# A change to a kernel

A Trainium2 kernel in raw Bass. Each change is traced through the code before it is run; then its result is given, and at the end why.

## The inputs

From the reference program:

~~~python
D_MODEL = 1024
BATCH = 1
SEQ = 1024
DEPTH = 2
CHUNK = 64
N_MIXERS = 2
N_SB_LAYERS = (DEPTH + 1) // 2
N_CV_LAYERS = DEPTH // 2
SB_HEADS = 16
SB_HEAD_DIM = D_MODEL // SB_HEADS
Q_BLOCK = 128
CONV_WIDTH = 31
N_EXPERTS = 16
N_GROUPS = 4
EXPERTS_PER_GROUP = N_EXPERTS // N_GROUPS
TOP_K = 2
D_EXPERT = 512
EXPERT_BLOCK = 256
NORM_EPS = 1e-6
kernel_name = "hybrid_stickbreak_conformer_groupmoe"
_drawn_inputs = setup_inputs
def setup_inputs(seed: int = 0) -> dict:
    key = jax.random.key(seed)
    ks = jax.random.split(key, 24)
    D, F, E = D_MODEL, D_EXPERT, N_EXPERTS
    nrm = lambda k, shape, s: jax.random.normal(k, shape, jnp.float32) * s
    return {
        "x": nrm(ks[0], (BATCH, SEQ, D), 1.0),
        "c": nrm(ks[1], (BATCH, D), 1.0),
        "norm1_g": 1.0 + nrm(ks[2], (DEPTH, D), 0.02),
        "norm2_g": 1.0 + nrm(ks[3], (DEPTH, D), 0.02),
        "w_ada": nrm(ks[4], (DEPTH, D, 6 * D), 0.5 * D ** -0.5),
        "b_ada": nrm(ks[5], (DEPTH, 6 * D), 0.02),
        "sb_w_qkv": nrm(ks[6], (N_SB_LAYERS, D, 3 * D), D ** -0.5),
        "sb_w_o": nrm(ks[7], (N_SB_LAYERS, D, D), D ** -0.5),
        "cv_w_in": nrm(ks[8], (N_CV_LAYERS, D, 2 * D), D ** -0.5),
        "cv_b_in": nrm(ks[9], (N_CV_LAYERS, 2 * D), 0.02),
        "cv_w_dw": nrm(ks[10], (N_CV_LAYERS, CONV_WIDTH, D), CONV_WIDTH ** -0.5),
        "cv_b_dw": nrm(ks[11], (N_CV_LAYERS, D), 0.02),
        "cv_ln_g": 1.0 + nrm(ks[12], (N_CV_LAYERS, D), 0.02),
        "cv_ln_b": nrm(ks[13], (N_CV_LAYERS, D), 0.02),
        "cv_w_out": nrm(ks[14], (N_CV_LAYERS, D, D), D ** -0.5),
        "cv_b_out": nrm(ks[15], (N_CV_LAYERS, D), 0.02),
        "w_router": nrm(ks[16], (D, E), D ** -0.5),
        "b_router": nrm(ks[17], (E,), 0.01),
        "moe_w_gate": nrm(ks[18], (DEPTH, E, D, F), D ** -0.5),
        "moe_w_up": nrm(ks[19], (DEPTH, E, D, F), D ** -0.5),
        "moe_w_down": nrm(ks[20], (DEPTH, E, F, D), F ** -0.5),
        "final_g": 1.0 + nrm(ks[21], (D,), 0.02),
    }
def setup_inputs(seed=0):
    import zlib
    import numpy as np
    out = dict(_drawn_inputs(seed))
    spreads = {}
    factors = {'cv_b_in': 4.233,
     'cv_b_dw': 3.283,
     'cv_ln_g': 3.633,
     'cv_ln_b': 4.353,
     'cv_b_out': 3.555,
     'final_g': 2.75}
    for name, (base, spread) in spreads.items():
        noise = np.random.default_rng([zlib.crc32(name.encode()), seed]).standard_normal(out[name].shape)
        drawn = base * np.exp(spread * noise) if base else spread * noise
        out[name] = __import__('jax').numpy.asarray(drawn.astype(out[name].dtype))
    for name, factor in factors.items():
        out[name] = (out[name] * factor).astype(out[name].dtype)
    return out
~~~

## The kernel

This version passes the check below. Parts that the changes do not touch are left out, as marked.

~~~python
from contextlib import ExitStack
import concourse.bass as bass
from concourse import mybir
P = 128
T, D, F, E = 1024, 1024, 512, 16
HEADS, HD = 16, 64
TT, DC = T // P, D // P
GROUPS, EPG = 4, 4
CW = 31
EPS = 1e-6
PIECE = DC * 512
ADA = 12
FIRST_ADA = 4
# ... lines 14 to 21 left out
PARTS = 4
# ... lines 23 to 25 left out
WIDTH = (P * FIRST, T - P * FIRST)
# ... lines 27 to 37 left out
def trunk(nc, x, c_col, b_ada, final_g, vec_cols, b_out, b_router, w_router, w_ada, w_qkv, w_o, w_in, w_out,
# ... lines 39 to 43 left out
    h_dram = [nc.dram_tensor(f"h_rows{l}", (T, D), f32, kind="Internal").ap() for l in range(2)]
    y_dram = [nc.dram_tensor(f"expert_rows{l}", (MAXBLK * UNIT, D), f32, kind="Internal").ap() for l in range(2)]
    ctx = ExitStack()
    with ctx:
        def sb(name, shape, dt=f32):
            return ctx.enter_context(nc.sbuf_tensor(name, shape, dt))
        def sem(name):
            return ctx.enter_context(nc.semaphore(name))
        xq = sb("xq", [P, TT, DC, P])
        kv = sb("kv", [P, 4 * PIECE])
        hT = sb("hT", [P, DC, T])
        ring = sb("ring", [P, 3, PIECE])
# ... lines 56 to 64 left out
        modc = sb("modc", [P, 6, 2, DC])
# ... lines 66 to 88 left out
        vslot = [kv[:, (2 + u) * PIECE:(3 + u) * PIECE] for u in range(2)]
        bias = oT[:, :, :].rearrange("p c t -> p (c t)").rearrange("p (u n) -> p u n", u=2)
        ada_first = [ring[:, 2, :], ring[:, 0, :], ring[:, 1, :], vslot[0]]
# ... lines 92 to 94 left out
        kT = kv[:, 0:2 * PIECE].rearrange("p (c t) -> p c t", c=DC)
        vt = kv[:, 2 * PIECE:4 * PIECE].rearrange("p (s f) -> p s f", s=TT)
        beta, omega, prob = hT[:, 0:2, :], hT[:, 2:4, :], hT[:, 4:6, :]
        probT = [hT[:, 6:8, :], ring[:, 2, D:3 * D].rearrange("p (u t) -> p u t", u=2)]
        oTs = [oT[:, :, :], bcA[:, :].rearrange("p (c t) -> p c t", c=DC)]
        UW = T + CW - 1
        u_all = kv[:, 0:DC * UW].rearrange("p (c t) -> p c t", c=DC)
        o_ = DC * UW
        xt = [kv[:, o_:o_ + FIRST * D].rearrange("p (t d) -> p t d", t=FIRST),
              ring[:, 1, 0:TILES[1] * D].rearrange("p (t d) -> p t d", t=TILES[1])]
        b_gated = ring[:, 1, 3 * D:4 * D]
# ... lines 106 to 116 left out
        hflat = hT[:, :, :].rearrange("p c t -> p (c t)")
# ... lines 118 to 123 left out
        spare = kv[:, 3 * PIECE:4 * PIECE]
        wset = [[ring[:, 0, :], ring[:, 1, :]], [kv[:, 0:PIECE], kv[:, PIECE:2 * PIECE]],
                [hflat[:, DC * P * 4:DC * P * 8], spare]]
        wdown = [[ring[:, 2, D * f:D * (f + 1)] for f in range(QUARTERS)],
                 [kv[:, 2 * PIECE + D * f:2 * PIECE + D * (f + 1)] for f in range(QUARTERS)],
# ... lines 129 to 137 left out
            spare[:, n * P:n * P + E * (TT + 1)].rearrange("p (e t) -> p e t", t=TT + 1) for n in (24, 26, 28))
        ps = ctx.enter_context(nc.psum_tensor("ps", [P, 8 * 512], f32))
        def bank(b, n=1):
            return ps[:, 512 * b:512 * (b + n)]
        const_made, quarters_made = sem("const_made"), sem("quarters_made")
        x_loaded, cols_loaded = [sem(f"x_loaded{h}") for h in range(2)], sem("cols_loaded")
# ... lines 144 to 149 stand in the diff
        bias_zeroed, ada_step, ada_summed, ada_reduced, row_kept = (
            sem("bias_zeroed"), sem("ada_step"), sem("ada_summed"), sem("ada_reduced"), sem("row_kept"))
        bc_loaded, gate_loaded, modc_loaded, modc_made = (sem("bc_loaded"), sem("gate_loaded"), sem("modc_loaded"),
                                                          sem("modc_made"))
        root_done = sem("root_done")
        sq_done, h_made, h_turned, h_kept, h_kept2 = (sem("sq_done"), sem("h_made"), sem("h_turned"), sem("h_kept"),
                                                      sem("h_kept2"))
        h_stored = [sem(f"h_stored{b}") for b in range(4)]
        at_loaded = [sem(f"at_loaded{k}") for k in range(3)]
        proj_done, proj_kept = sem("proj_done"), sem("proj_kept")
        z_done, sig_done, omega_done, scanned = sem("z_done"), sem("sig_done"), sem("omega_done"), sem("scanned")
        prob_made, prob_turned, probT_kept, av_done = (sem("prob_made"), sem("prob_turned"), sem("probT_kept"),
                                                       sem("av_done"))
        oT_kept, wo_done, wo_scaled, x_again, x_made = (sem("oT_kept"), sem("wo_done"), sem("wo_scaled"),
                                                        sem("x_again"), sem("x_made"))
        cv_loaded = [sem(f"cv_loaded{k}") for k in range(3)]
        values_done, gates_done, usig_done, u_done, conv_done = (
            sem("values_done"), sem("gates_done"), sem("usig_done"), sem("u_done"), sem("conv_done"))
        conv_turned, conv_kept, diag_made, taps_summed, taps_kept = (
            sem("conv_turned"), sem("conv_kept"), sem("diag_made"), sem("taps_summed"), sem("taps_kept"))
        ln_root, ln_scaled, bn_made, normed, turned_back, ln_done = (
            sem("ln_root"), sem("ln_scaled"), sem("bn_made"), sem("normed"), sem("turned_back"),
            sem("ln_done"))
        x_biased, shift_loaded = sem("x_biased"), [sem(f"shift_loaded{u}") for u in range(2)]
        out_done, out_kept, out_read, out_used = sem("out_done"), sem("out_kept"), sem("out_read"), sem("out_used")
        both = lambda name: [sem(f"{name}{l}") for l in range(2)]
# ... lines 176 to 178 left out
        bounds_made, table_summed, table_made = both("bounds_made"), both("table_summed"), both("table_made")
        w_loaded = [[sem(f"w_loaded{s}{k}") for k in range(3)] for s in range(3)]
        warmed, idx_made, idx_next = sem("warmed"), both("idx_made"), both("idx_next")
        x_gathered = [[sem(f"x_gathered{l}{u}") for u in range(2)] for l in range(2)]
        x_turned, x_scaled, xT_kept = both("x_turned"), both("x_scaled"), both("xT_kept")
# ... lines 184 to 190 stand in the diff
        final_made, out_stored = sem("final_made"), [sem(f"out_stored{b}") for b in range(2)]
        block = ctx.enter_context(nc.Block())
        MOD = [(0, 0, 1, 2), (0, 3, 4, 5), (1, 0, 1, 2), (1, 3, 4, 5), (0, 3, 4, 5), (1, 3, 4, 5)]
        def set_of(e):
            return e % 3 if e < E - 1 else 1
        def pieces_before(l, e):
            return l * sum(set_of(o) == set_of(e) for o in range(E)) + sum(set_of(o) == set_of(e) for o in range(e))
        def qk_bank(n):
            return 0 if n % 2 else 6
# ... lines 200 to 209 left out
        def turn_bank(n, t):
            return (2, 4, 2, 4, 2, 0, 2, 0)[t] if n == 3 else (0, 2, 0, 2, 4, 2, 4, 2)[t] if n == 0 else 0 if (n, t) == (2, TT - 1) else 2 * (t % 2)
        def turned_there(n, t):
            return max([k for k in range(t) if turn_bank(n, k) == turn_bank(n, t)], default=-1)
# ... lines 214 to 236 left out
        def reduced_after(cc):
            return sum(cc >= after for after in GROUP_AFTER)
# ... lines 239 to 248 left out
        def _(sp):
            sp.dma_start(cols[:, :], vec_cols).then_inc(cols_loaded, 16)
            sp.dma_start(wr[:, :, :], w_router).then_inc(cols_loaded, 16)
            sp.dma_start(brt[:, :], b_router.partition_broadcast(P)).then_inc(cols_loaded, 16)
            def load_x(h):
                tiles = slice(TT // 2 * h, TT // 2 * (h + 1))
                sp.dma_start(xq[:, tiles, :, :].rearrange("p t c j -> p t (c j)"),
# ... lines 256 to 271 stand in the diff
                if 2 <= j <= 4:
                    with sp.Fori(*((1, 4), (4, 7), (7, REST_ADA // 2))[j - 2]) as i:
                        for u in range(2):
                            sp.wait_ge(ada_summed, 2 * i + u - 1)
                            sp.dma_start(vslot[u], w_ada[ds(2 * i + u + FIRST_ADA, 1)].rearrange("a p n -> (a p) n")
                                         ).then_inc(ada_loaded[u], 16)
            for l in range(2):
                sp.wait_ge(stored[l], 16)
            def part(ap, q):
                return ap[:, PIECE // PARTS * q:PIECE // PARTS * (q + 1)]
            def load_gate_up(s, k, src):
                for q in range(PARTS):
# ... lines 284 to 320 left out
            sp.wait_ge(h_turned, 2 * TT)
# ... lines 322 to 340 left out
            for j in range(10):
# ... lines 342 to 351 left out
                for q in range(PARTS):
                    sp.dma_start(part(ring[:, j % 3, :], q), part(src, q)).then_inc(cv_loaded[j % 3], 16)
# ... lines 354 to 373 left out
        def _(pool):
# ... lines 375 to 403 left out
            def load_modc(n):
                l, shift, scale, gate = MOD[n]
                with nc.allow_non_contiguous_dma("a vector by its chunks, to columns"):
                    for k, j in enumerate((shift, scale)):
                        if n >= 4:
                            for q in range(QUARTERS):
                                pool.dma_start(modc[UNIT * q:UNIT * (q + 1), n, k, :],
                                               mod_quarter(l, j, q)).then_inc(modc_loaded, 16)
                        else:
                            pool.dma_start(modc[:, n, k, :], mod_col(l, j)).then_inc(modc_loaded, 16)
# ... lines 414 to 424 left out
            def store_rows(g):
                pool.wait_ge(row_kept, g + 1)
                for k in range(4):
                    m = FIRST_ADA + 4 * g + k
                    pool.dma_start(mod_dram[512 * m:512 * (m + 1)].unsqueeze(0), ada_out[32 * k:32 * k + 1, g % 2, :]
                                   ).then_inc(row_stored[g % 2], 16)
            for n in range(REST_ADA):
                if n >= 2:
                    pool.wait_ge(ada_summed, n - 1)
                pool.dma_start(bias[0:1, n % 2, :], b_ada[:, 512 * (FIRST_ADA + n):512 * (FIRST_ADA + n + 1)]
# ... lines 435 to 443 left out
            for qb in range(TT):
# ... lines 445 to 447 left out
                if qb in (3, 4):
                    if qb == 3:
                        pool.wait_ge(zeros_made, 1)
                    pool.dma_start(y_dram[qb - 3][MINBLK * E * UNIT:, :].rearrange("(b p) d -> p b d", p=P),
                                   ring[:, 2, 0:D].unsqueeze(1).to_broadcast([P, (MAXBLK - MINBLK * E) * UNIT // P, D])).then_inc(
                                       stored[qb - 3], 16)
            def moe(l):
# ... lines 455 to 481 left out
                pool.wait_ge(rows_stored[l], 1)
                for t in range(TT):
                    if t >= 4:
                        pool.wait_ge(x_added[l], t - 3)
                    for k in range(2):
# ... lines 487 to 493 stand in the diff
            pool.wait_ge(x_made, 2 * TT)
            store_h(1, TT - 1)
            load_gate_quarters(0, 5)
            moe(0)
            load_gate(1, 2)
            def make_taps(n):
                c = SUMMED[n][1]
                shape = [P, QUARTERS * TAP_SETS, 32]
                nc.gpsimd.tensor_tensor(tap_set.rearrange("p (s m) -> p s m", m=32),
                                        fold.unsqueeze(1).to_broadcast(shape),
                                        w_tap[:, 32 * c:32 * c + 32].unsqueeze(2).to_broadcast(shape),
                                        ALU.mult).then_inc(diag_made, 1)
# ... lines 506 to 520 left out
        def _(act):
# ... lines 522 to 525 left out
            def square(n, t):
                if n == 1:
                    spare_row = ring[:, 2, 3 * D:4 * D] if t < TT - 1 else bcB[:, :]
# ... lines 529 to 536 left out
            def norm_keep(n, t):
                act.wait_ge(h_turned, TT * n + t + 1)
                for c in range(4):
                    ins = nc.scalar.activation(hT[:, c, t * P:(t + 1) * P],
                                               bank(turn_bank(n, t))[:, c * P:(c + 1) * P], ACT.Identity,
                                               bias=modc[:, n, 0, c:c + 1], scale=modc[:, n, 1, c:c + 1])
                ins.then_inc(h_kept, 1)
# ... lines 544 to 546 left out
            def keep_rows(g):
                if g >= 2:
                    act.wait_ge(row_stored[g % 2], 64 * (g // 2))
                act.wait_ge(ada_reduced, g + 1)
                nc.scalar.activation(ada_out[:, g % 2, :], bank(4 + g % 2), ACT.Copy).then_inc(row_kept, 1)
            act.wait_ge(const_made, 2)
            for h in range(2):
                act.wait_ge(x_loaded[h], 16)
# ... lines 555 to 563 stand in the diff
                    keep_rows(kept)
                    kept += 1
                act.wait_ge(proj_done, cc + 1)
                src = bank(qk_bank(cc), 2)
                if cc < 8:
                    nc.scalar.activation(xq[:, :, cc, :], src.rearrange("p (t j) -> p t j", t=TT),
                                         ACT.Copy).then_inc(proj_kept, 1)
                else:
                    nc.scalar.activation(kT[:, cc - 8, :], src, ACT.Copy).then_inc(proj_kept, 1)
# ... lines 573 to 576 left out
            for t in range(TT):
                act.wait_ge(proj_done, 16 + 2 * (t + 1))
                nc.scalar.activation(vt[:, t, :], bank(qk_bank(t), 2), ACT.Copy).then_inc(proj_kept, 1)
# ... lines 580 to 592 left out
            def keep_turned(p, u):
# ... lines 594 to 597 left out
                for k in range(turn_chunks(qb)):
# ... lines 599 to 601 left out
                    nc.scalar.activation(probT[p % 2][:, u, n0:n1], bank(4 + n % 2)[:, 0:n1 - n0],
                                         ACT.Copy).then_inc(probT_kept, 1)
            def keep_outputs(group):
# ... lines 605 to 608 left out
                nc.scalar.activation(oTs[qb % 2][:, 4 * half:4 * half + 4, :],
                                     bank(6).rearrange("p (c t) -> p c t", c=4), ACT.Copy).then_inc(oT_kept, 1)
# ... lines 611 to 629 left out
            def moe(l):
# ... lines 631 to 654 left out
                nc.scalar.activation(ss[:, 0:1], eps[:, :], ACT.Copy).then_inc(rows_stored[l], 1)
# ... lines 656 to 658 left out
            act.wait_ge(modc_made, 4)
            for t in range(TT):
                norm_keep(1, t)
# ... lines 662 to 671 left out
            for t in range(TT + 2):
# ... lines 673 to 676 left out
                if t >= 2:
                    norm_keep(2, t - 2)
                if t == FIRST + 1:
                    gate(0)
            def keep_chunk(n):
                h, c = TURNED[n]
                act.wait_ge(conv_turned, n + 1)
                nc.scalar.activation(xt[h][:, :, c * P:(c + 1) * P],
                                     bank(0, 2)[:, 0:WIDTH[h]].rearrange("p (t j) -> p t j", j=P),
                                     ACT.Copy).then_inc(conv_kept, 1)
# ... lines 687 to 706 left out
            def keep_out(n):
                act.wait_ge(out_done, n + 1)
                nc.scalar.activation(xt[0][:, n // 2, 512 * (n % 2):512 * (n % 2) + 512], out_bank(n // 2, n % 2),
                                     ACT.Copy).then_inc(out_kept, 1)
            act.wait_ge(h_turned, 3 * TT)
# ... lines 712 to 771 left out
            norm_keep(3, 0)
            late_square(5)
            roots(3, 5)
            norm_keep(3, 1)
            norm_keep(3, 2)
            late_square(6)
            roots(3, 6)
            norm_keep(3, 3)
            norm_keep(3, 4)
            late_square(7)
            roots(3, 7)
            norm_keep(3, 5)
            keep_scores(1, 0)
            norm_keep(3, 6)
            norm_keep(3, 7)
# ... lines 787 to 792 left out
        def _(dve):
# ... lines 794 to 804 left out
            def norm_scale(n, t):
                dve.wait_ge(root_done, TT * n + t + 1)
                step(V.reciprocal(rstd[:, t:t + 1], rstd[:, t:t + 1]))
                if n == 4:
                    if t >= 2:
                        dve.wait_ge(out_stored[t % 2], 16 * (t // 2))
                    V.scalar_tensor_tensor(hbuf[t % 2], xtile(t), rstd[:, t:t + 1], bcA[:, :], ALU.mult,
                                           ALU.mult).then_inc(final_made, 1)
                    return
                if t >= 4 and n != 1:
                    dve.wait_ge(h_turned, TT * n + t - 3)
                    if n == 3:
                        dve.wait_ge(h_stored[t % 4], 16 * (TT // 4 + t // 4))
                V.tensor_scalar(hrow(n, t), xtile(t), rstd[:, t:t + 1], None, ALU.mult).then_inc(h_made, 1)
            def norm_keep(n, t):
                dve.wait_ge(h_turned, TT * n + t + 1)
                for c in range(4, DC):
                    ins = V.tensor_scalar(hT[:, c, t * P:(t + 1) * P], bank(turn_bank(n, t) + 1)[:, (c - 4) * P:(c - 3) * P],
                                          modc[:, n, 1, c:c + 1], modc[:, n, 0, c:c + 1], ALU.mult, ALU.add)
                ins.then_inc(h_kept2, 1)
            def make_modc(n):
                gain = norm_c[:, DC * n:DC * (n + 1)] if n < 4 else norm_quarters[:, DC * (n - 4):DC * (n - 3)]
                V.scalar_tensor_tensor(modc[:, n, 1, :], modc[:, n, 1, :], 1.0, gain,
                                       ALU.add, ALU.mult).then_inc(modc_made, 1)
            for t in range(4):
# ... lines 830 to 845 stand in the diff
                norm_keep(0, t)
            V.memset(oT[:, :, :], 0.0).then_inc(bias_zeroed, 1)
            dve.wait_ge(h_turned, TT)
            def sum_pieces(g, first=False):
                if not first:
# ... lines 851 to 857 stand in the diff
                            dve.wait_ge(ada_step, 28 * g + 7 * k + c)
                        ins = V.scalar_tensor_tensor(ada_sum[k], vslot[u][:, 512 * c:512 * c + 512],
                                                     cond[:, c:c + 1], ada_sum[k] if c else bias[:, u, :],
                                                     ALU.mult, ALU.add)
                        ins.then_inc(ada_step if c < DC - 1 else ada_summed, 1)
            sum_pieces(0, first=True)
            with dve.Fori(1, ADA_GROUPS) as g:
                sum_pieces(g)
            def probabilities(p, u):
                w, g = (p // DC + 1) * P, 2 * p + u
                dve.wait_ge(omega_done, g + 1)
                V.tensor_tensor_scan(pbuf[:, u, D - w:D][:, ::-1], omega[:, u, 0:w][:, ::-1], omega[:, u, 0:w], 1.0,
                                     ALU.mult, ALU.bypass).then_inc(scanned, 1)
# ... lines 871 to 874 left out
                V.tensor_tensor(prob[:, u, 0:w], beta[:, u, 0:w], pbuf[:, u, D - w + 1:D + 1],
                                ALU.mult).then_inc(prob_made, 1)
            def add_projection(qb, half):
                n, cs = 2 * qb + half, slice(512 * half, 512 * half + 512)
# ... lines 879 to 882 left out
                V.tensor_tensor(xt, wo_bank(qb, half), bcC[:, cs], ALU.mult).then_inc(wo_scaled, 1)
                dve.wait_ge(wo_scaled, n + 1)
                V.tensor_tensor(xt, xt, bcB[:, cs], ALU.add).then_inc(x_made, 1)
            dve.wait_ge(proj_done, 32)
            V.memset(ring[:, 2, 0:D], 0.0).then_inc(zeros_made, 1)
# ... lines 888 to 902 left out
            def moe(l):
# ... lines 904 to 927 left out
                biased = mark(V.tensor_tensor(sel, score, brt[:, :].unsqueeze(1).to_broadcast([P, TT, E]), ALU.add))
# ... lines 929 to 936 left out
                step(V.tensor_reduce(grouped(rank), beats, AX.X, ALU.add))
                step(V.scalar_tensor_tensor(grouped(best), grouped(rank), 2.0, s4, ALU.is_lt, ALU.mult))
                step(V.tensor_reduce(gs.rearrange("p t g -> p (t g)"), grouped(best), AX.X, ALU.add))
                step(V.tensor_reduce(top, gs, AX.X, ALU.max))
                step(V.tensor_tensor(same, gs, top.to_broadcast([P, TT, GROUPS]), ALU.is_equal))
                step(V.tensor_tensor(same, same, pref_g[:, :, :], ALU.mult))
# ... lines 943 to 946 left out
                both_picked = mark(V.scalar_tensor_tensor(
                    route_both[:, :, 1:].rearrange("p (g j) t -> p t g j", j=EPG), rank.rearrange(by_group, j=EPG), 2.0,
                    group.unsqueeze(3).to_broadcast([P, TT, GROUPS, EPG]), ALU.is_lt, ALU.mult))
                for k in range(2):
                    V.scalar_tensor_tensor(grouped(chosen[:, k, :, :]), grouped(rank), float(k), in_group, ALU.is_equal,
                                           ALU.mult)
                after(both_picked)
                flat = [ap.rearrange("p e t -> p (e t)") for ap in (route_run, reset, route_both)]
                V.tensor_tensor_scan(flat[0], flat[1], flat[2], 0.0, ALU.mult, ALU.add).then_inc(picked[l], 1)
                dve.wait_ge(counted[l], 1)
                step(V.tensor_scalar(slot_i[:, 0, :], bank(5)[:, P:P + E], float(UNIT - 1), None, ALU.add))
                step(V.tensor_single_scalar(slot_i[:, 1, :], slot_i[:, 0, :], -UNIT, ALU.bitwise_and))
                step(V.tensor_scalar(padded, slot_i[:, 1, :], float(UNIT * MINBLK), None, ALU.max))
                step(V.tensor_tensor_scan(ends, padded, zero, 0.0, ALU.add, ALU.add))
# ... lines 961 to 964 left out
                placed = mark(V.tensor_tensor(first_row, bank(5)[:, 0:P].rearrange("p (t e) -> p t e", t=TT),
                                              padded.unsqueeze(1).to_broadcast([P, TT, E]), ALU.add))
# ... lines 967 to 969 left out
                picked_rows = mark(V.tensor_tensor(products, first_row.unsqueeze(1).to_broadcast([P, 2, TT, E]), chosen,
                                                   ALU.mult))
                after(masked)
                made_even = mark(V.tensor_tensor(last, last, odd, ALU.add))
                after(picked_rows)
                summed = mark(V.tensor_reduce(wts[:, :, :], products, AX.X, ALU.add))
                after(made_even)
                pair = 0.5 / UNIT
                V.tensor_scalar(bounds[:, E + 1:E + 2], ends[0:1, E - 1:E], pair, None, ALU.mult)
                V.tensor_scalar(bounds[:, E + 2:E + 3], ends[0:1, E - 1:E], pair, -1.0, ALU.mult, ALU.add)
                V.tensor_scalar(bounds[:, E + 3:E + 4], ends[0:1, E - 1:E], pair, -2.0, ALU.mult, ALU.add)
                V.tensor_scalar(bounds[:, 1:E + 1], ends[0:1, :], 1.0 / UNIT, None, ALU.mult).then_inc(bounds_made[l], 1)
# ... lines 982 to 994 left out
                V.tensor_scalar(low_row, low_hot, tokid[:, 0:1], None, ALU.mult).then_inc(hot_made[l], 1)
                by_choice = [ap.rearrange("p (k t) s -> p k t s", k=2) for ap in (low_tile, low_hot)]
                V.tensor_tensor(by_choice[0], by_choice[1],
                                tile_first[:, :].unsqueeze(1).unsqueeze(3).to_broadcast([P, 2, TT, UNIT]),
                                ALU.mult).then_inc(hot_made[l], 1)
                dve.wait_ge(table_summed[l], 1)
                V.tensor_scalar(slot_tok[:, :], bank(6)[:, 0:TABLE], float(QUARTERS), quarter_of[:, 0:1], ALU.mult,
                                ALU.add).then_inc(table_made[l], 1)
                step(V.tensor_tensor(products, sc.unsqueeze(1).to_broadcast([P, 2, TT, E]), chosen, ALU.mult))
                step(V.tensor_reduce(wts[:, :, :], products, AX.X, ALU.add))
                total = top.rearrange("p t e -> p (t e)")
                step(V.tensor_tensor(total, wts[:, 0, :], wts[:, 1, :], ALU.add))
                step(V.reciprocal(total, total))
                step(V.tensor_tensor(wts[:, :, :], wts[:, :, :], total.unsqueeze(1).to_broadcast([P, 2, TT]), ALU.mult))
                moved, scaled = (modc[:, 4 + l, k, :].unsqueeze(2).to_broadcast([P, DC, UNIT]) for k in range(2))
                def scale_rows(b, u, gathers, first=False):
# ... lines 1011 to 1015 left out
                    V.tensor_tensor(xs_c, xs_c, scaled, ALU.mult).then_inc(x_scaled[l], 1)
                def move_rows(b):
                    dve.wait_ge(x_scaled[l], b + 1)
                    V.tensor_tensor(xT, xs_c, moved, ALU.add).then_inc(xT_kept[l], 1)
                def gated_half(b):
                    dve.wait_ge(silu_done[l], b + 1)
                    V.tensor_tensor(ha, sg, bank(0)[:, P:2 * P], ALU.mult).then_inc(ha_made[l], 1)
# ... lines 1023 to 1025 left out
                def keep_y(b, half):
                    dve.wait_ge(down_done[l], b + 1)
                    V.tensor_tensor(yo[half], bank(6)[:, 0:QUARTER],
                                    bcC[:, 0:QUARTER], ALU.mult).then_inc(y_kept[l], 1)
                dve.wait_ge(modc_made, 6)
# ... lines 1031 to 1063 left out
                    dve.wait_ge(haT_kept[l], 2 * before + u)
                    gated_half(2 * before + u)
                    dve.wait_ge(y_stored[l][1 - u], 16 * QUARTERS * (before if u else two_before))
                    keep_y(2 * two_before + 1 + u, 1 - u)
                    turn_ha(2 * before + u)
# ... lines 1069 to 1075 stand in the diff
                                       ALU.add).then_inc(x_added[l], 1)
            norm_keep(1, 0)
            norm_scale(1, TT - 1)
            for t in range(1, TT):
                norm_keep(1, t)
            dve.wait_ge(const_made, 6)
            V.tensor_copy(lane[:, :], iota_i[:, :])
            moe(0)
            for t in range(TT + 2):
# ... lines 1085 to 1088 left out
                if t >= 2:
                    norm_keep(2, t - 2)
            V.memset(u_all[:, :, 0:CW - 1], 0.0)
            V.tensor_reduce(fold, ident[:, :].rearrange("p (j m) -> p m j", j=TAPS), AX.X, ALU.add).then_inc(diag_made, 1)
            def gated(i):
# ... lines 1094 to 1097 left out
                V.scalar_tensor_tensor(in_parts(h, u_all[:, c, at:at + WIDTH[h]]), parts(h, values_bank(i)),
                                       b_in_c[:, c:c + 1], in_parts(h, usig[:, i % 2, 0:WIDTH[h]]), ALU.add,
                                       ALU.mult).then_inc(u_done, 1)
# ... lines 1101 to 1109 left out
            def scales(g, n):
                dve.wait_ge(ln_root, g + n)
                step(V.reciprocal(ln_rstd[:, g:g + n], ln_var[:, g:g + n]))
                V.scalar_tensor_tensor(ln_shift[:, g:g + n], bn_all[:, g:g + n, 0], -1.0,
                                       ln_rstd[:, g:g + n], ALU.mult, ALU.mult).then_inc(ln_scaled, n)
            gated(0)
            for d, (h, c) in enumerate(VECTOR):
# ... lines 1117 to 1120 left out
                for k in range(CW):
# ... lines 1122 to 1129 left out
                    if k == 0:
                        ins = V.tensor_scalar(new, old, w_dw_c[:, c, 0:1], b_dw_c[:, c:c + 1], ALU.mult, ALU.add)
                    else:
                        ins = V.scalar_tensor_tensor(new, old, w_dw_c[:, c, k:k + 1], new, ALU.mult, ALU.add)
# ... lines 1134 to 1136 left out
            def add_output(t):
                y = xt[0][:, t, :] if t < FIRST else y_new
                if t < FIRST:
                    dve.wait_ge(out_kept, 2 * t + 2)
                    step(V.tensor_tensor(y, y, bcC[:, :], ALU.mult))
                else:
                    for half in range(2):
                        n, cs = 2 * t + half, slice(512 * half, 512 * half + 512)
                        dve.wait_ge(out_done, n + 1)
                        V.tensor_tensor(y[:, cs], out_bank(t, half), bcC[:, cs], ALU.mult).then_inc(out_read, 1)
# ... lines 1147 to 1149 left out
                V.tensor_tensor(xtile(t), xtile(t), y, ALU.add).then_inc(out_used, 1)
            def add_bias(t):
                step(V.tensor_tensor(xtile(t), xtile(t), b_gated, ALU.add))
            dve.wait_ge(gate_loaded, 96)
            dve.wait_ge(bc_loaded, 16)
            step(V.tensor_tensor(b_gated, b_gated, bcC[:, :], ALU.mult))
# ... lines 1156 to 1167 left out
            V.tensor_tensor(xtile(TT - 1), xtile(TT - 1), b_gated, ALU.add).then_inc(x_biased, 1)
# ... lines 1169 to 1172 left out
            norm_keep(3, 0)
            norm_scale(3, 4)
            norm_keep(3, 1)
            norm_scale(3, 5)
            add_output(6)
            norm_keep(3, 2)
            norm_scale(3, 6)
            norm_keep(3, 3)
            norm_keep(3, 4)
            add_output(7)
            norm_keep(3, 5)
            norm_scale(3, 7)
            norm_keep(3, 6)
            norm_keep(3, 7)
# ... lines 1187 to 1190 left out
                    combine(1, t)
                if t:
                    norm_scale(4, t - 1)
        @block.tensor
        def _(pe):
# ... lines 1196 to 1207 stand in the diff
                ins.then_inc(ada_used, 1)
            def turn_modulation(n):
                pe.wait_ge(ada_row, n + 1)
                for c in range(4 * n, 4 * n + 4):
                    ins = mm(bank(4)[:, c:c + 1], kv[:, c * P:(c + 1) * P], ones[:, 0:1], start=True, stop=True)
                if n == FIRST_ADA - 1:
                    ins.then_inc(row_turned, 1)
            def turn(n, t):
                pe.wait_ge(h_made, TT * n + t + 1)
                if n == 1 and t == 1:
                    pe.wait_ge(wo_scaled, 2 * TT)
                if turned_there(n, t) >= 0:
                    turned(n, turned_there(n, t))
                for c in range(DC):
                    ins = nc.tensor.transpose(bank(turn_bank(n, t), 2)[:, c * P:(c + 1) * P],
                                              hrow(n, t)[:, c * P:(c + 1) * P], ident[:, :])
                ins.then_inc(h_turned, 1)
            def turned(n, t):
                pe.wait_ge(h_kept, TT * n + t + 1)
                pe.wait_ge(h_kept2, TT * n + t + 1)
            def logits(n, half):
                tiles = range(TT // 2 * half, TT // 2 * (half + 1))
                for t in tiles:
                    turned(n, t)
                for c in range(DC):
                    for g, t in enumerate(tiles):
                        ins = mm(bank(4 + half)[32 * g:32 * g + 32, 0:P], wr[:, c, :], hT[:, c, t * P:(t + 1) * P],
                                 start=(c == 0), stop=(c == DC - 1), skip_group_check=True)
                ins.then_inc(logits_done[n // 2], 1)
# ... lines 1237 to 1243 stand in the diff
            modulation(0)
            turn(0, 0)
            modulation(1)
            turn_modulation(0)
# ... lines 1248 to 1267 stand in the diff
                j, q = cc // 4, cc % 4
                if q == 0:
                    pe.wait_ge(at_loaded[j % 3], 16 * (j // 3 + 2))
                if cc >= 2:
                    pe.wait_ge(proj_kept, cc - 1)
                for half in range(2):
                    if cc >= 2 or half:
                        ins = project_rows(cc, half, range(DC))
                ins.then_inc(proj_done, 1)
                while reduced < reduced_after(cc):
# ... lines 1278 to 1280 left out
                    for k in range(4):
                        ins = mm(bank(4 + reduced % 2)[32 * k:32 * k + 32, :], ones[:, 0:32], ada_sum[k], start=True,
# ... lines 1283 to 1285 left out
            for t in range(TT):
                if t == 0:
                    pe.wait_ge(at_loaded[1], 48)
                    pe.wait_ge(at_loaded[2], 48)
                pe.wait_ge(proj_kept, 15 + t)
                for half in range(2):
                    for c in range(DC):
                        ins = mm(bank(qk_bank(t) + half), hT[:, c, t * P:(t + 1) * P],
                                 ring[:, (4 + half) % 3, 512 * c:512 * c + 512], start=(c == 0), stop=(c == DC - 1))
                    ins.then_inc(proj_done, 1)
            def scores(p):
# ... lines 1297 to 1301 left out
                for n0 in range(0, w, 512):
                    n1 = min(w, n0 + 512)
                    for u in range(2):
                        mm(z_of(p, u)[:, n0:n1], xq[HD * u:HD * u + HD, qb, c, :], kT[HD * u:HD * u + HD, c, n0:n1],
                           start=True, stop=n1 < w)
                for u in range(2):
                    mm(z_of(p, u)[:, w - P:w], identb[:, :], maskb[:, :], start=False, stop=True).then_inc(z_done, 1)
# ... lines 1309 to 1319 left out
            def values(p):
# ... lines 1321 to 1324 left out
                for s in range(qb + 1):
                    for u in range(2):
                        at = c * P + HD * u
                        ins = mm(bank(6)[HD * u:HD * u + HD, (c % 4) * P:(c % 4 + 1) * P], vt[:, s, at:at + HD],
# ... lines 1329 to 1331 left out
            def project(qb, half, chunks):
                for c in chunks:
                    if c == 0:
                        if qb == 0 and half == 0:
                            pe.wait_ge(at_loaded[0], 64)
                            pe.wait_ge(at_loaded[1], 64)
# ... lines 1338 to 1343 left out
                    ins = mm(wo_bank(qb, half), oTs[qb % 2][:, c, :], ring[:, half, 512 * c:512 * c + 512],
# ... lines 1345 to 1366 left out
            def moe(l):
# ... lines 1368 to 1372 left out
                mm(bank(5)[:, P:P + E], ones[:, :], route_run[:, :, TT], start=True, stop=True)
                mm(bank(5)[:, 0:P], upper[:, :], route_both[:, :, 1:].rearrange("p e t -> p t e"), start=True, stop=False)
                mm(bank(5)[:, 0:P], ones[:, :], route_run[:, :, 0:TT].rearrange("p e t -> p t e"), start=False,
# ... lines 1376 to 1381 left out
                for k, low in enumerate((low_row, low_tile)):
                    pe.wait_ge(hot_made[l], k + 1)
                    for n in range(2 * TT):
                        for q in range(QUARTERS):
                            ins = mm(bank(6)[UNIT * q:UNIT * (q + 1), 0:TABLE], low[:, n, :], high_hot[:, n, :],
# ... lines 1387 to 1409 left out
                def expert(e):
                    s, pieces = set_of(e), 16 * PARTS * (pieces_before(l, e) + 1)
                    first = ends[e - 1] if e else 0
                    for k in range(2):
                        pe.wait_ge(w_loaded[s][k], pieces)
# ... lines 1415 to 1417 left out
                    with pe.Fori(first + 1, ends[e]) as b:
                        gate_up(b, s)
                        pe.wait_ge(w_loaded[s][2], pieces)
# ... lines 1421 to 1434 left out
            def gated_input(i, part):
# ... lines 1436 to 1438 left out
                if c % 4 == 0:
                    pe.wait_ge(cv_loaded[j % 3], 16 * PARTS * (j // 3 + 1))
# ... lines 1441 to 1463 left out
            def sum_taps(n):
# ... lines 1465 to 1474 left out
                for i in range(TAP_SETS):
                    rows = 32 * min(TAPS, CW - TAPS * i)
                    for b in range(2 - h):
                        for q in range(QUARTERS):
                            ins = mm(bank(sums_bank(n) + b)[32 * q:32 * q + 32, 0:w],
# ... lines 1480 to 1497 left out
            def project_out(t, half):
                n = 2 * t + half
                if n < 2:
                    if half:
                        pe.wait_ge(taps_kept, len(SUMMED))
                    pe.wait_ge(cv_loaded[(8 + half) % 3], 16 * PARTS * ((8 + half) // 3 + 1))
# ... lines 1504 to 1510 left out
                for c in range(DC):
                    ins = mm(out_bank(t, half), hT[:, c, t * P:(t + 1) * P],
                             ring[:, (8 + half) % 3, 512 * c:512 * c + 512], start=(c == 0), stop=(c == DC - 1))
                ins.then_inc(out_done, 1)
            gated_input(0, 0)
            turn(2, FIRST)
            turn(2, FIRST + 1)
            gated_input(0, 1)
            turn(2, FIRST + 2)
            turned(2, TT - 1)
# ... lines 1521 to 1555 left out
            turn(3, 0)
            project_out(6, 0)
            turn(3, 1)
            project_out(6, 1)
            turn(3, 2)
            project_out(7, 0)
            turn(3, 3)
            turn(3, 4)
            project_out(7, 1)
            turn(3, 5)
            logits(3, 0)
            turn(3, 6)
            turn(3, 7)
            logits(3, 1)
            moe(1)
def kernel(**inputs):
    import numpy as np
    import concourse.bacc as bacc
    from concourse.bass_utils import run_bass_kernel_spmd
    a = {k: np.asarray(v) for k, v in inputs.items()}
    def pieces(w, k, order=None):
# ... lines 1577 to 1582 stand in the diff
        return v.reshape(QUARTERS, DC, UNIT).transpose(0, 2, 1).reshape(P, DC)
    def rows(w, k):
        return np.ascontiguousarray(w.reshape(-1, k, P, w.shape[-1]).transpose(0, 2, 1, 3)).reshape(-1, P, k * w.shape[-1])
    def gate_up(gate, up):
        halves = [v.reshape(-1, QUARTERS, DC, UNIT, 2, 2, P).transpose(0, 2, 1, 3, 4, 5, 6).reshape(-1, DC, P, 2, 2, P)
                  for v in (gate, up)]
        w = np.stack(halves, axis=5).transpose(0, 3, 2, 1, 4, 5, 6)
        return np.ascontiguousarray(w).reshape(-1, P, DC * 512)
    shifts = np.pad(a["cv_w_dw"][0][:, :D // 2], ((0, 1), (0, 0))).reshape(TAP_SETS, TAPS, 4, QUARTERS, 32)
    dw = a["cv_w_dw"][0].reshape(CW, DC, P).transpose(2, 1, 0).reshape(P, DC * CW)
    data = {
        "x": a["x"].reshape(T, D),
        "c_col": col(a["c"]),
        "b_ada": a["b_ada"].reshape(1, -1),
        "final_g": a["final_g"],
        "vec_cols": np.concatenate([col(a["c"]), col(a["cv_b_in"]), dw, col(a["cv_b_dw"]), col(a["cv_ln_g"]),
                                    col(a["cv_ln_b"])]
                                   + [col(a[f"norm{k}_g"][l]) for l in range(2) for k in (1, 2)]
                                   + [col(a["b_ada"].reshape(-1)[0:2 * D])]
                                   + [quarter_col(a["norm2_g"][l]) for l in range(2)], axis=1),
        "b_out": a["cv_b_out"].reshape(D),
# ... lines 1604 to 1610 stand in the diff
        "w_gate_up": gate_up(a["moe_w_gate"], a["moe_w_up"]),
        "w_down": rows(a["moe_w_down"].reshape(-1, QUARTERS, F // P, UNIT, D).transpose(0, 2, 1, 3, 4), F // P),
        "w_taps": shifts.transpose(1, 4, 2, 3, 0).reshape(P, P),
    }
    nc = bacc.Bacc("TRN2", target_bir_lowering=False, num_devices=1)
    arrays, args = {}, []
    for name, v in data.items():
        v = np.ascontiguousarray(v)
        arrays[f"in_{name}"] = v
        args.append(nc.dram_tensor(f"in_{name}", v.shape, mybir.dt.from_np(v.dtype), kind="ExternalInput").ap())
    out = nc.dram_tensor("out_x", (T, D), mybir.dt.float32, kind="ExternalOutput").ap()
    trunk(nc, *args, out)
    r = run_bass_kernel_spmd(nc, [arrays], core_ids=[0])
    return r.results[0]["out_x"].reshape(1, T, D)
~~~

## The check

Each version is built for the chip and then run in the instruction-level simulator with its race detector on. The run must end, and the outputs must be finite and agree with the reference within bounds. A version can fail by a data race, a semaphore race, a deadlock, NaN or inf, wrong values, a read of memory that it has not written, or a refusal by the build. The simulator fills memory that was never written with NaN and refuses most reads of bytes that still belong to an earlier tile. The race detector takes semaphore waits and drains, with what follows from them, as order. Queue order serves between TensorE's matmuls and transposes, except in the row-tile case below; on another engine it does not order a compute instruction's write after an earlier compute instruction's read, whatever the distance. It also counts as data races, when nothing orders them, two engines on one PSUM bank and 32-partition quadrant, reads included; two matmuls from different row tiles of one tiling mode into one bank and quadrant; and two Pool instructions in which different Q7 cores both read or both write the same 16 partitions, the cores being counted from each operand's start partition. A wait on an engine's compute instruction covers its earlier compute instructions. Most reads of SBUF or PSUM bytes last written under another tensor's name are refused, padding included.

## Change 1, to the kernel above

~~~diff
--- before.py
+++ after.py
@@ -144,6 +144,8 @@
         cond_made = sem("cond_made")
         zeros_made = sem("zeros_made")
         ada_loaded = [sem(f"ada_loaded{u}") for u in range(2)]
+        last_loaded = [sem(f"last_loaded{b}") for b in range(2)]
+        first_cols_loaded, chunk_made = sem("first_cols_loaded"), sem("chunk_made")
         bias_loaded = [sem(f"bias_loaded{u}") for u in range(2)]
         row_stored = [sem(f"row_stored{u}") for u in range(2)]
         ada_used, ada_row, row_turned = sem("ada_used"), sem("ada_row"), sem("row_turned")
@@ -184,7 +186,7 @@
         up_done, silu_done, ha_made, haT_kept = both("up_done"), both("silu_done"), both("ha_made"), both("haT_kept")
         down_done, y_kept = both("down_done"), both("y_kept")
         stored = both("stored")
-        y_gathered = [[sem(f"y_gathered{l}{b}") for b in range(4)] for l in range(2)]
+        y_gathered = [sem(f"y_gathered{b}") for b in range(4)]
         x_added, rows_stored = both("x_added"), both("rows_stored")
         y_stored = [[sem(f"y_stored{l}{u}") for u in range(2)] for l in range(2)]
         dve_step, g_loaded = sem("dve_step"), sem("g_loaded")
@@ -256,16 +258,22 @@
                              x[P * TT // 2 * h:P * TT // 2 * (h + 1), :].rearrange("(t p) d -> p t d", p=P)
                              ).then_inc(x_loaded[h], 16)
             load_x(0)
-            for n in range(FIRST_ADA):
-                sp.dma_start(ada_first[n], w_ada[n]).then_inc(ada_loaded[0] if n == 3 else at_loaded[(n + 2) % 3], 16)
+            for n in range(FIRST_ADA - 1):
+                sp.dma_start(ada_first[n], w_ada[n]).then_inc(at_loaded[(n + 2) % 3], 16)
+            for b in range(2):
+                cs = slice(PIECE // 2 * b, PIECE // 2 * (b + 1))
+                sp.dma_start(ada_first[3][:, cs], w_ada[3][:, cs]).then_inc(last_loaded[b], 16)
             for j in range(8):
                 if j < 3:
                     sp.wait_ge(ada_used, (2, 3, 4)[j])
                 else:
                     sp.wait_ge(proj_done, (4, 8, 12, 16, 32)[j - 3])
-                sp.dma_start(ring[:, j % 3, :], w_qkv[j] if j < 6 else w_o[j - 6]).then_inc(at_loaded[j % 3], 16)
                 if j == 0:
+                    sp.dma_start(ring[:, 0, 0:D], w_qkv[0][:, 0:D]).then_inc(first_cols_loaded, 16)
                     load_x(1)
+                    sp.dma_start(ring[:, 0, D:PIECE], w_qkv[0][:, D:PIECE]).then_inc(at_loaded[0], 16)
+                else:
+                    sp.dma_start(ring[:, j % 3, :], w_qkv[j] if j < 6 else w_o[j - 6]).then_inc(at_loaded[j % 3], 16)
                 if j == 2:
                     for u in range(2):
                         sp.dma_start(vslot[u], w_ada[FIRST_ADA + u]).then_inc(ada_loaded[u], 16)
@@ -487,7 +495,7 @@
                         pool.indirect_dma_start(
                             out=ygat[t % 4][:, k, :], out_offset=None, in_=y_dram[l],
                             in_offset=bass.IndirectOffsetOnAxis(ap=dest[:, k, t:t + 1], axis=0)
-                        ).then_inc(y_gathered[l][t % 4], 16)
+                        ).then_inc(y_gathered[t % 4], 16)
             for t in range(TT - 1):
                 store_h(1, t)
             nc.gpsimd.iota(iota_i[:, :], pattern=[[1, P]], base=0, channel_multiplier=0).then_inc(const_made, 1)
@@ -555,9 +563,15 @@
                 for t in range(TT // 2 * h, TT // 2 * (h + 1)):
                     square(0, t)
                 roots(0, TT // 2 * h, TT // 2)
-                act.wait_ge(modc_made, 1)
                 for t in range(TT // 2 * h, TT // 2 * (h + 1)):
-                    norm_keep(0, t)
+                    if h:
+                        act.wait_ge(modc_made, 1)
+                        norm_keep(0, t)
+                    else:
+                        act.wait_ge(h_turned, t + 1)
+                        nc.scalar.activation(hT[:, 0:4, t * P:(t + 1) * P],
+                                             bank(turn_bank(0, t)).rearrange("p (c j) -> p c j", c=4), ACT.Copy
+                                             ).then_inc(h_kept, 1)
             kept = 0
             for cc in range(16):
                 while kept < reduced_after(cc - 1):
@@ -830,16 +844,29 @@
                 norm_scale(0, t)
             dve.wait_ge(cols_loaded, 48)
             step(V.tensor_scalar(b_ada_c[:, DC:2 * DC], b_ada_c[:, DC:2 * DC], 1.0, None, ALU.add))
+            def keep_raw(t):
+                dve.wait_ge(h_turned, t + 1)
+                V.tensor_copy(hT[:, 4:8, t * P:(t + 1) * P],
+                              bank(turn_bank(0, t) + 1).rearrange("p (c j) -> p c j", c=4)).then_inc(h_kept2, 1)
             for n in range(FIRST_ADA):
+                if n == 3:
+                    keep_raw(2)
+                    keep_raw(3)
                 dve.wait_ge(ada_used, n + 1)
                 V.tensor_copy(kv[:, 512 * n:512 * n + 512], bank(4 + n)).then_inc(ada_row, 1)
+                if n < 2:
+                    keep_raw(n)
             dve.wait_ge(row_turned, 1)
             step(V.tensor_tensor(modc[:, 0, 1, :], bank(4)[:, DC:2 * DC], b_ada_c[:, DC:2 * DC], ALU.add))
             V.tensor_tensor(modc[:, 0, 0, :], bank(4)[:, 0:DC], b_ada_c[:, 0:DC], ALU.add)
             V.tensor_tensor(modc[:, 0, 1, :], modc[:, 0, 1, :], norm_c[:, 0:DC], ALU.mult).then_inc(modc_made, 1)
             dve.wait_ge(modc_made, 1)
-            for t in range(TT // 2):
-                norm_keep(0, t)
+            dve.wait_ge(h_kept, TT // 2)
+            dve.wait_ge(h_kept2, TT // 2)
+            for c in range(DC):
+                first_half = hT[:, c, 0:T // 2]
+                V.tensor_scalar(first_half, first_half, modc[:, 0, 1, c:c + 1], modc[:, 0, 0, c:c + 1], ALU.mult,
+                                ALU.add).then_inc(chunk_made, 1)
             for t in range(TT // 2, TT):
                 norm_scale(0, t)
             for t in range(TT // 2, TT):
@@ -851,7 +878,7 @@
                     dve.wait_ge(ada_reduced, g)
                 for k in range(4):
                     u = k % 2
-                    dve.wait_ge(ada_loaded[u], 32 * g + 16 * (k // 2) + 32 - 16 * u)
+                    dve.wait_ge(ada_loaded[u], 32 * g + 16 * (k // 2) + 16)
                     dve.wait_ge(bias_loaded[u], 32 * g + 16 * (k // 2) + 16)
                     for c in range(DC):
                         if c:
@@ -1069,7 +1096,7 @@
                 dve.wait_ge(y_stored[l][1], 16 * QUARTERS * before)
                 keep_y(2 * pairs - 1, 1)
             def combine(l, t):
-                dve.wait_ge(y_gathered[l][t % 4], 32 * (t // 4 + 1))
+                dve.wait_ge(y_gathered[t % 4], 32 * (TT // 4 * l + t // 4 + 1))
                 step(V.scalar_tensor_tensor(xtile(t), ygat[t % 4][:, 0, :], wts[:, 0, t:t + 1], xtile(t), ALU.mult,
                                             ALU.add))
                 V.scalar_tensor_tensor(xtile(t), ygat[t % 4][:, 1, :], wts[:, 1, t:t + 1], xtile(t), ALU.mult,
@@ -1196,12 +1223,12 @@
             mm = nc.tensor.matmul
             pe.wait_ge(cond_made, 2)
             def modulation(n):
-                if n == 3:
-                    pe.wait_ge(ada_loaded[0], 16)
-                else:
+                if n < 3:
                     pe.wait_ge(at_loaded[(n + 2) % 3], 16)
                 for c in range(DC):
                     q = c % QUARTERS
+                    if n == 3 and c % 4 == 0:
+                        pe.wait_ge(last_loaded[c // 4], 16)
                     ins = mm(bank(4 + n)[32 * q:32 * q + 32, :], cond_wide[:, c, :],
                              ada_first[n][:, 512 * c:512 * c + 512],
                              start=(c < QUARTERS), stop=(c >= QUARTERS), skip_group_check=True)
@@ -1237,7 +1264,9 @@
             def project_rows(cc, half, chunks):
                 j, q = cc // 4, cc % 4
                 for c in chunks:
-                    ins = mm(bank(qk_bank(cc) + half), ring[:, j % 3, 512 * c + P * q:512 * c + P * q + P],
+                    if half == 0 and cc == 0:
+                        pe.wait_ge(chunk_made, c + 1)
+                    ins = mm(bank(qk_bank(cc) + half), ring[:, j % 3, D * q + P * c:D * q + P * c + P],
                              hT[:, c, 512 * half:512 * half + 512], start=(c == 0), stop=(c == DC - 1))
                 return ins
             pe.wait_ge(const_made, 2)
@@ -1248,20 +1277,20 @@
             turn(0, 1)
             modulation(2)
             turn_modulation(1)
+            turn(0, 2)
+            turn(0, 3)
             modulation(3)
             turn_modulation(2)
             turn_modulation(3)
-            turn(0, 2)
-            turn(0, 3)
-            turned(0, TT // 2 - 1)
+            pe.wait_ge(first_cols_loaded, 16)
+            project_rows(0, 0, range(DC))
             pe.wait_ge(at_loaded[0], 32)
-            project_rows(0, 0, range(DC))
+            project_rows(1, 0, range(6))
             turn(0, 4)
             turn(0, 5)
-            project_rows(1, 0, range(DC // 2))
+            project_rows(1, 0, range(6, DC))
             turn(0, 6)
             turn(0, 7)
-            project_rows(1, 0, range(DC // 2, DC))
             turned(0, TT - 1)
             reduced = 0
             for cc in range(16):
@@ -1577,6 +1606,9 @@
         w = w.reshape(-1, k, P, w.shape[-1] // 512, 512).transpose(0, 3, 2, 1, 4)
         w = w.reshape(-1, P, k * 512)
         return np.ascontiguousarray(w if order is None else w[order])
+    def by_columns(w):
+        qk = w[:4].reshape(4, P, DC, 4, P).transpose(0, 1, 3, 2, 4).reshape(4, P, DC * 512)
+        return np.concatenate([qk, w[4:]])
     def col(v):
         return v.reshape(-1, P).T
     def quarter_col(v):
@@ -1604,7 +1636,7 @@
         "b_router": a["b_router"],
         "w_router": np.pad(a["w_router"].reshape(DC, P, E).transpose(1, 0, 2), ((0, 0), (0, 0), (0, 32 - E))),
         "w_ada": pieces(a["w_ada"], DC),
-        "w_qkv": pieces(a["sb_w_qkv"], DC),
+        "w_qkv": by_columns(pieces(a["sb_w_qkv"], DC)),
         "w_o": pieces(a["sb_w_o"], DC),
         "w_in": pieces(a["cv_w_in"], DC, [2, 0, 3, 1]),
         "w_out": pieces(a["cv_w_out"], DC),
~~~

### Trace

1. Hunks.
 - Semaphores: `last_loaded[2]`, `first_cols_loaded` and `chunk_made` are added; `y_gathered` shrinks from 8 to 4, so the total is unchanged.
 - Pool: gathers increment `y_gathered[t % 4]`.
 - SP: `w_ada[3]` goes to `vslot[0]` in two halves. `w_qkv[0]` goes to ring slot 0 as columns 0:1024, then 1024:4096 after `load_x(1)`.
 - ACT: for tiles 0..3, raw copies of PSUM into `hT[:, 0:4]`.
 - DVE: `keep_raw` fills `hT[:, 4:8]`; then an in-place scale and shift of `hT[:, c, 0:512]`, incrementing `chunk_made`.
 - DVE: the `ada_loaded` threshold becomes +16 for both u; `combine` gets a new threshold.
 - PE: `modulation(3)` waits per half, `project_rows` uses a new weight index and the new waits, and turns and projections are reordered.
 - Host: `by_columns` re-lays pieces 0..3 of w_qkv.

2. `y_gathered`. Each (l, t) brings two gathers of 16. For b=0: l=0 t=0 gives 32, t=4 gives 64; l=1 t=0 gives 96, t=4 gives 128. The wait `32 * (TT // 4 * l + t // 4 + 1)` gives 32, 64, 96, 128. Can a later gather help an earlier wait? The t=4 gathers follow `pool.wait_ge(x_added[l], t - 3)` = 1, which combine(l,0) raises after its own wait. The l=1 gathers follow `rows_stored[1]`, which depends on layer-1 routing by DVE, queued after every layer-0 combine. Each wait has one set of increments that can meet it.

3. `last_loaded`. Half b covers `PIECE // 2 * b`, 2048 columns, which is chunks 4b..4b+3. The PE waits at c=0 for `last_loaded[0]` and at c=4 for `last_loaded[1]`. Chunk 3 ends at column 2048, so it stays in half 0. `vslot[0]` is rewritten at j=2 after `ada_used` 4, raised by the last matmul of modulation(3), which follows both half waits. The overwrite is ordered.

4. `ada_loaded[0]`. The old first 16 from n=3 is gone. At j=2 the count reaches 16, at i=1 it reaches 32. The waits for u=0 are g=0: 16 (k=0), 32 (k=2); g=1: 48, 64. For u=1 the old value 32g+16(k//2)+32-16 equals the new one. Load i=1, u=0 waits `ada_summed` 1, after the first sum. The counts agree.

5. Ring slot 0. `at_loaded[0]` gets 16 (w_ada[1]), 32 (rest of w_qkv[0]), 48 (j=3), 64 (j=6), as before. Both parts of w_qkv[0] follow `ada_used` 2, when modulation(1) has read slot 0. Cc=0 reads columns 128c..128c+127 below 1024, covered by `pe.wait_ge(first_cols_loaded, 16)`. Cc=1 reads 1024..2047, after `pe.wait_ge(at_loaded[0], 32)`. The j=3 rewrite waits `proj_done` 4, after both. This is closed.

6. Weight layout. A piece is [P, c(8), 512]; `reshape(4, P, DC, 4, P).transpose(0, 1, 3, 2, 4)` places (q, c) at 1024q + 128c, equal to `D * q + P * c`. Pieces 0..3 serve cc 0..15 with j=cc//4. Pieces 4 and 5 stay in the old order, and the value projection still indexes `512 * c`. The last case is q=3, c=7: 3072+896+128 = 4096, in bounds.

7. Does the new PE/DVE/ACT order lock?
 - PE: mod0, turn0, mod1, turn_mod0 (ada_row 1), turn1, mod2, turn_mod1 (ada_row 2), turn2 (h_kept and h_kept2 at 1), turn3 (both at 2), mod3, turn_mod2 (3), turn_mod3 (4).
 - DVE: copy0, keep_raw0 (h_turned 1), copy1, keep_raw1 (h_turned 2), copy2 (ada_used 3), keep_raw2 and keep_raw3 (h_turned 3, 4), copy3 (ada_used 4).
 - Row 2 needs only turn0 and mod1. Row 4 needs turn3 and mod3, both ahead of turn_mod3. Turn3 needs keep_raw1, which needs turn1.
 - ACT's copies need only `h_turned` 1..4. `x_loaded[1]` needs `ada_used` 2, with no tie to the ACT second half. No cycle appears.

8. PSUM in the turns. Tiles 0..3 use bank pairs 0/1, 2/3, 0/1, 2/3; ACT reads the lower bank and DVE the upper one, so the two never share a bank. Turn2 and turn3 wait for both readers of tiles 0 and 1. Modulation uses banks 4..7 and turn_modulation bank 4, after copy0 by `ada_row` 1.

9. The removed `turned(0, TT // 2 - 1)`. Does project_rows(1,0) into bank 0 still follow ACT's read of tile 2? Project_rows(0,0) waits `chunk_made` 1..8. Before the first chunk DVE executes `dve.wait_ge(h_kept, TT // 2)` and `dve.wait_ge(h_kept2, TT // 2)`, so ACT's and DVE's reads come first. Bank 6 for cc=0 was read by copy2, covered by `ada_row` 3; bank 7 by copy3, covered by 4. Turn(0,4) into banks 4 and 5: DVE's modc reads of bank 4 precede `modc_made`, which precedes `chunk_made`. Ordered.

10. Split accumulation. Cc=1 half 0 opens bank 0 with c=0..5, then turns 4 and 5 write banks 4/5 and 2/3, then c=6,7. A start clears only its own bank's bits, as the Trainium skill's PSUM page states, so bank 0's sums survive. Turns 6 and 7 use 4/5 and 2/3, with waits on tiles 4 and 5. The main loop skips half 0 of cc 0 and 1, so nothing is repeated or missing.

11. Values of `hT`. The PSUM rows hold the transposed normalised x; raw copies keep them. Four tiles per chunk then get times modc[...,1,...] plus modc[...,0,...], as `norm_keep` does. DVE reading after DVE needs a wait or an explicit drain (the VectorE page warns that the automatic drain after every DVE op does not make this safe): `h_kept2` 4 and `modc_made` 1 are both waited for. Source and destination are identical, not partly overlapping. PE reads chunk c only after `chunk_made` c+1. ACT's half-1 writes use columns 512 onward, disjoint.

12. Operand legality. `hT[:, 0:4, 128 columns]` and the rearranged bank are both [128, 4, 128] fp32; DVE has one PSUM input. ACT.Copy is already used from PSUM. The DMA slices are plain 2-D with 128 partitions.

13. ACT's wait on `modc_made` moved. The squares of tiles 4..7 no longer stand behind it. Their scratch row is left out of print. The h=0 squares already ran ungated, and roots use separate columns. Norm_keep(0, 4..7) on ACT still waits `modc_made` 1 and `h_turned`. No printed line shows a conflict.

14. Counts after the change: `h_kept` and `h_kept2` gain 4 in the first half and 4 in the second, so `TT * n + t + 1` still holds for n=1..3.

15. No fault was found. The riskiest new access is the in-place rewrite of `hT[:, c, 0:512]`, along with bank 0 reused by cc=1. Both are closed by the `h_kept`/`h_kept2` waits before the chunks and by `pe.wait_ge(chunk_made, c + 1)`. What remains is the unprinted square scratch. The forecast is a pass.

Verdict before the run: it passes the check (chance of passing: 88 in 100).

### Result

The version passed the check. It also gave the right result on a Trainium2 chip.

## Why change 1 passed

A near version failed with a semaphore race:

~~~text
SemaphoreRace: PE (I-6480) waits for semaphore $109 last_loaded >= 16, which can be met by SP (I-59) (incremented it to 16) and also by SP (I-62) (incremented it to 64): on hardware the wait may pass after either.
~~~

From that version to this one:

~~~diff
--- before.py
+++ after.py
@@ -145,5 +145,6 @@
         zeros_made = sem("zeros_made")
         ada_loaded = [sem(f"ada_loaded{u}") for u in range(2)]
-        last_loaded, first_cols_loaded, chunk_made = sem("last_loaded"), sem("first_cols_loaded"), sem("chunk_made")
+        last_loaded = [sem(f"last_loaded{b}") for b in range(2)]
+        first_cols_loaded, chunk_made = sem("first_cols_loaded"), sem("chunk_made")
         bias_loaded = [sem(f"bias_loaded{u}") for u in range(2)]
         row_stored = [sem(f"row_stored{u}") for u in range(2)]
@@ -260,7 +261,7 @@
             for n in range(FIRST_ADA - 1):
                 sp.dma_start(ada_first[n], w_ada[n]).then_inc(at_loaded[(n + 2) % 3], 16)
-            for q in range(PARTS):
-                quarter = slice(PIECE // PARTS * q, PIECE // PARTS * (q + 1))
-                sp.dma_start(ada_first[3][:, quarter], w_ada[3][:, quarter]).then_inc(last_loaded, 16)
+            for b in range(2):
+                cs = slice(PIECE // 2 * b, PIECE // 2 * (b + 1))
+                sp.dma_start(ada_first[3][:, cs], w_ada[3][:, cs]).then_inc(last_loaded[b], 16)
             for j in range(8):
                 if j < 3:
@@ -1227,6 +1228,6 @@
                 for c in range(DC):
                     q = c % QUARTERS
-                    if n == 3 and c % (DC // PARTS) == 0:
-                        pe.wait_ge(last_loaded, 16 * (c // (DC // PARTS) + 1))
+                    if n == 3 and c % 4 == 0:
+                        pe.wait_ge(last_loaded[c // 4], 16)
                     ins = mm(bank(4 + n)[32 * q:32 * q + 32, :], cond_wide[:, c, :],
                              ada_first[n][:, 512 * c:512 * c + 512],
~~~

The easiest place to break is the split load of `w_ada[3]`. Two SP DMAs fill the halves of `ada_first[3]` with no wait between them, and PE reads the first half before it waits for the second.

The line that keeps it right is `last_loaded = [sem(f"last_loaded{b}") for b in range(2)]`. Each semaphore gets one DMA of 16, so `pe.wait_ge(last_loaded[c // 4], 16)` can be met only by the half that chunks 4b to 4b+3 read.

The near version issued four quarter DMAs on one semaphore and waited for 16, 32, 48 and 64 at c = 0, 2, 4 and 6. The message says the wait for 16 can be met by I-59 or by I-62, likely the first and last quarters. The deciding rule is in the Trainium skill's DMA page: completion is not FIFO per issuing engine, and two DMAs in flight that are waited for separately need a semaphore each, since engine increments of a later one can fill an earlier count. The message applies the same rule.

`first_cols_loaded` separates the first 1024 columns of `w_qkv[0]` from the rest in the same way. The in-place scaling of `hT` is held by the waits for `h_kept` and `h_kept2` at 4 and then by `chunk_made` c+1.

The trace in hindsight. The forecast was right. Step 3 decided the place where the near version failed: each half has its own `last_loaded[b]`, and chunk 3 ends at column 2048. It checked that both waits cover their halves, but did not say that sharing one semaphore between the loads would be the race. Steps 7 to 9 close the reordered turns and bank reuse. Step 13 rested on the unprinted scratch row of `square`, and step 2 on the unprinted place of the layer-0 `combine` calls; the pass settles both for the simulator, and the chip gave the right result.

To carry over. When one load is split into several DMAs in flight together so that a consumer can start on the first piece, check that every piece waited for separately has its own semaphore, because rising thresholds on a shared one do not tell which piece has landed.
